# A change to a kernel

A Trainium2 kernel in raw Bass for eight cores. Each change is traced through the code before it is run; then its result is given, and at the end why.

## The inputs

From the reference program:

~~~python
D_MODEL = 1024
BATCH = 1
SEQ = 512
DEPTH = 1
MEM_LEN = 256
N_BRANCH = 3
CONV_WIDTH = D_MODEL // 2
CONV_TAPS = 3
SSM_WIDTH = D_MODEL // 2
SSM_GROUP = 16
SSM_GROUPS = SSM_WIDTH // SSM_GROUP
SSM_STATE = 64
XATTN_HEADS = 4
XATTN_HEAD_DIM = 128
XATTN_WIDTH = XATTN_HEADS * XATTN_HEAD_DIM
D_FF = 4 * D_MODEL
GATE_COLS = N_BRANCH * D_MODEL
IN_COLS = GATE_COLS + 3 * CONV_WIDTH + SSM_WIDTH + XATTN_WIDTH
ALPHA = (2.0 * DEPTH) ** 0.25
BETA = (8.0 * DEPTH) ** -0.25
LN_EPS = 1e-5
DT_MIN = 1e-3
DT_MAX = 1e-1
kernel_name = "hybrid_gated_conv_s5_xattn_deepnorm"
~~~

The reference program's inputs, by name, type and shape, before any split over the cores:

~~~text
x: float32 [1, 512, 1024]
mem: float32 [1, 256, 1024]
w_in: float32 [1, 1024, 5632]
b_gate: float32 [1, 3072]
conv_w: float32 [1, 3, 512]
w_conv_out: float32 [1, 512, 1024]
ssm_lam_re: float32 [1, 32, 64]
ssm_lam_im: float32 [1, 32, 64]
ssm_log_dt: float32 [1, 32]
ssm_b_re: float32 [1, 32, 64, 16]
ssm_b_im: float32 [1, 32, 64, 16]
ssm_c_re: float32 [1, 32, 16, 64]
ssm_c_im: float32 [1, 32, 16, 64]
ssm_d: float32 [1, 512]
w_glu: float32 [1, 512, 2048]
w_kv: float32 [1, 1024, 1024]
w_xattn_out: float32 [1, 512, 1024]
w_out: float32 [1, 1024, 1024]
ln1_g: float32 [1, 1024]
ln1_b: float32 [1, 1024]
w_up: float32 [1, 1024, 4096]
b_up: float32 [1, 4096]
w_down: float32 [1, 4096, 1024]
b_down: float32 [1, 1024]
ln2_g: float32 [1, 1024]
ln2_b: float32 [1, 1024]
~~~

## The kernel

This version passes the check below. Parts that the changes do not touch are left out, as marked.

~~~python
import math
from collections import namedtuple
from contextlib import ExitStack
import numpy as np
import concourse.bass as bass
from concourse import mybir
F32 = mybir.dt.float32
F32R = mybir.dt.float32r
I32 = mybir.dt.int32
ALU = mybir.AluOpType
ACT = mybir.ActivationFunctionType
AX = mybir.AxisListType
CORES = 8
P = 128
S, D, M = 512, 1024, 256
OWN = S // CORES
PREFIX = S - OWN
HALF = D // 2
KD = D // P
CW = D // 2
CB = CW // P
HEADS = CB
MT = M // P
GCH, NST = 16, 64
PAIRS = CW // GCH // 2
BP = PAIRS // CB
CHUNK = P
CHUNKS = S // CHUNK
LAST0 = 3 * CHUNK
OWN0 = PREFIX
D_FF = 4 * D
FP = D_FF // D
ALPHA = 2.0 ** 0.25
EPS = 1e-5
SCALE = float(P) ** -0.5
GATE_COLS = 3 * D
CONV_COL, U_COL, Q_COL = GATE_COLS, GATE_COLS + 3 * CW, GATE_COLS + 4 * CW
UNIT = 2048
SLOTS = 10
PARTS = [("x0", 1), ("u0", 1), ("x1", 1), ("u1", 1), ("ch", 4), ("g0", 4), ("g1", 4), ("bq", 4), ("mem", 1), ("kv", 4),
         ("g2", 4), ("conv", 2), ("xo", 2), ("glub", 2), ("glua", 2), ("out", 4), ("up", 4 * FP), ("down", 4 * FP)]
FIRST = {}
N_UNITS = 0
for _name, _n in PARTS:
    FIRST[_name] = N_UNITS
    N_UNITS += _n
U_ROOM, MEM_ROOM, KV_ROOM = SLOTS, SLOTS + 1, SLOTS + 3
ROOMS = {FIRST["glub"]: U_ROOM, FIRST["glua"]: MEM_ROOM, FIRST["glua"] + 1: MEM_ROOM + 1, FIRST["up"] + 4: KV_ROOM}
N_PLACES = SLOTS + len(ROOMS)
PLACE = []
# ... lines 51 to 54 left out
HALF_UNIT = UNIT // 2
UNDER_WAY = 3
FEW_UNDER_WAY = [*range(FIRST["g2"], FIRST["glub"]), *range(FIRST["up"] + 12, FIRST["down"] + 4)]
SPLIT_BUFS = 3
SPLIT_UNITS = [FIRST["u1"]] + [FIRST["ch"] + i for i in range(4)] + [FIRST["kv"] + i for i in range(4)]
N_DVE_HALVES = 2 * 5
BU_AT = 4
WARM = 3
DIRECT = [n for n in range(N_UNITS) if n not in SPLIT_UNITS + [FIRST["x0"], FIRST["x1"], FIRST["mem"]]]
def used(n):
    return DIRECT.index(n) + 1
def half_of(name, kt):
    if name == "u1":
        return kt // 2
    return 2 * SPLIT_UNITS.index(FIRST[name]) + kt
LAM_RE, LAM_IM, LOG_DT = 0, PAIRS, 2 * PAIRS
B_RE = 3 * PAIRS
B_IM = B_RE + PAIRS * GCH
D_SKIP = B_IM + PAIRS * GCH
TAPS = D_SKIP + CB
B_UP = TAPS + 3 * CB
N_PARAMS = B_UP + D_FF // P
B_DOWN, LN_ROWS = 6, 8
BIAS_GROUPS, BIAS_ROWS = 4, 8
GROUP = P // BIAS_GROUPS
PICK = 2 * 2 * OWN
UNREAD = {ACT.Exp: 41, ACT.Gelu_apprx_tanh: 42, ACT.Sigmoid: 43, ACT.Sqrt: 44}
MAGIC = 1.5 * 2.0 ** 23
LOG2E = 1.0 / math.log(2.0)
LN2_HI, LN2_LO = 0.693359375, math.log(2.0) - 0.693359375
TWO_PI_1 = 6.28125
TWO_PI_2 = round((2 * math.pi - TWO_PI_1) * 2 ** 19) / 2.0 ** 19
TWO_PI_3 = 2 * math.pi - TWO_PI_1 - TWO_PI_2
ANGLE_MAX = 1.0e5
TURN = 2 * 3.1415925
DT, MAG, ANG, TURNS, T1, T2, T3, T4, KR, KI, RDEN, A128R, A128I, A64R, A64I = range(15)
SIN, COS = range(2)
SEMAPHORES = """
    ident_ready steps_ready rates_in params_in c_in bias_in
    unit_used half_used hi_ready lo_ready kv_lo first_hi first_lo x_hi x_lo xo_ready mem_hi mem_lo
    u_out k_out k_T kT_out v_out bt_done bt_out uo_T uo_out e_done e_out m_done m_read acc_used
    c_out cz_ready cz_T conv_read z_ready bq_out bq_T bqT_out bu_done bu_read
    gates_out scores_done neg_max exps_done probs_ready probs_T pT_out o_done o_out
    states_ready y_done y_ready ys_ready gb_out merged m_T mT_out
    gain_done gain_out ln_stats ln_mixed var_ready sd_ready x1_ready x1_T x1T_out
    hpre_ready h_T relu_act h_ready result_ready
    angles sines bd_ready powers_ready mag_ready zeros_ready marks_ready pick_ready bias_hi bias_ready taps_done quarter_ready alpha_ready mixers_ready c_ready
    dve_chain pool_chain
""".split()
def build(nc, xu_in, xT_in, mem_in, units_in, halves_in, quarters_in, params_in, c_in, bias_in, out):
    with ExitStack() as stack:
        def sbuf(name, *dims, dt=F32):
            return stack.enter_context(nc.sbuf_tensor(name, [P, *dims], dt))
        def two_turns(first, then, n):
            with nc.sbuf_tensor(first, [P, n], F32R) as parts:
                pass
            return parts, sbuf(then, n)
        def part(region, at, *dims):
            n = int(np.prod(dims))
            flat = region[:, at:at + n]
            if len(dims) == 1:
                return flat
            names = "abcd"[:len(dims)]
            return flat.rearrange(f"p ({' '.join(names)}) -> p {' '.join(names)}", **dict(zip(names[1:], dims[1:])))
        KS = KD // 2
        W1 = PAIRS * (OWN + 1)
        N_DECAYS = 4 * W1
        ring = sbuf("ring", SLOTS, UNIT)
        x_parts, x_room = two_turns("x_parts", "x_room", N_DECAYS + 2 * KD * M)
        w_parts, split_room = two_turns("w_parts", "split_room", 2 * SPLIT_BUFS * HALF_UNIT)
        u_room = sbuf("u_room", CHUNKS * CW)
        x0_parts, kv_room = two_turns("x0_parts", "kv_room", 2 * MT * CW)
        mixers = sbuf("mixers", 2, P)
        powers = sbuf("powers", 2 * PAIRS * CHUNK)
# ... lines 129 to 142 left out
        small = sbuf("small", 64)
        alpha_I = sbuf("alpha_I", P)
        ps = stack.enter_context(nc.psum_tensor("ps", [P, 8, 512], F32))
        xh, xl = (part(x_parts, i * KS * S, KS, S) for i in range(2))
        x3h, x3l = (part(x_parts, 2 * KS * S + i * KS * P, KS, P) for i in range(2))
        E = [part(x_room, c * PAIRS * CHUNK, PAIRS, CHUNK) for c in range(2)]
# ... lines 149 to 154 left out
        w_hi = [part(w_parts, i * HALF_UNIT, HALF_UNIT) for i in range(SPLIT_BUFS)]
        w_lo = [part(w_parts, (SPLIT_BUFS + i) * HALF_UNIT, HALF_UNIT) for i in range(SPLIT_BUFS)]
# ... lines 157 to 164 left out
        C = part(split_room, next(late), 2, PAIRS, 2 * GCH)
# ... lines 166 to 179 left out
        angle = [part(x_room, 2 * KS * (S + P), PAIRS, CHUNK), pw[1]]
# ... lines 181 to 184 left out
        BT = part(bu_room, 0, 2, CB, P)
# ... lines 186 to 197 left out
        s = namedtuple("Semaphores", SEMAPHORES)(*[stack.enter_context(nc.semaphore(n)) for n in SEMAPHORES])
        def several(name, n):
            return [stack.enter_context(nc.semaphore(f"{name}{i}")) for i in range(n)]
        unit_in, first_in = several("unit_in", N_PLACES), several("first_in", 4)
        last_in, out_in = several("last_in", 5), several("out_in", 2)
        WARM_BANK = 7
        U_BANK, C_BANK, H_BANK, CZ_BANK, UO_BANK, BT_BANK = 0, 4, 5, 4, 0, (0, 1)
        E_BANK, M_BANK, BU_BANK, B_BANK, Q_BANK, BQT_BANK = (0, 1), (2, 4), 2, 6, 7, 0
        K_BANK, V_BANK, KT_BANK, S_BANK, PT_BANK, O_BANK = (1, 6), (7, 0), (1, 7), 0, 7, 0
        GATE_BANK, YA_BANK, Y_BANK, YC_BANK, GA_BANK, GB_BANK = (6, 5, 5), 2, 3, 4, 5, 1
        MT_BANK, OUT_BANK, GAIN_BANK, LN_BANK, X1T_BANK = 7, 6, (0, 3, 4, 0), (7, 1), 5
        UP_BANK, HT_BANK, DOWN_BANK = (0, 1, 3, 6), ((7, 5), (4, 0)), 2
        def bank(i):
            return ps[:, i, :]
        def states_of(first, n):
            return ps[:, first:first + 2, :].rearrange("p a n -> p (a n)").rearrange("p (q n) -> p q n", n=n)[:, 0:PAIRS, :]
        def bu_of(c):
            return ps[:, BU_BANK:BU_BANK + BP, c * CB * OWN:(c + 1) * CB * OWN].rearrange("p a (b t) -> p b a t", t=OWN)
        def by_pair(a):
            return a.rearrange("p (b a) t -> p b a t", a=BP)
        def raw_half(n, i):
            return places[PLACE[n]][:, i * HALF_UNIT:(i + 1) * HALF_UNIT]
        def first_x(kt):
            return raw_half(kt // 2, kt % 2)[:, 0:S]
        def first_w(kt):
            return raw_half(kt // 2, kt % 2)[:, S:S + CW]
        def first_x_cols(cols):
            return ring[:, 0:2, :].rearrange("p a (t n) -> p a t n", t=2)[:, :, :, cols]
        def by_load(a):
            return a.rearrange("p (a t) n -> p a t n", a=2)
        def raw_kts(n, cols):
            return places[PLACE[n]].rearrange("p (t n) -> p t n", n=cols)
        def landed(engine, n):
            if n in (FIRST["x0"], FIRST["u0"]):
                for kt in range(KS):
                    engine.wait_ge(first_in[kt], 16)
            else:
                engine.wait_ge(unit_in[PLACE[n]], 16 * PLACE[2:n + 1].count(PLACE[n]))
        block = stack.enter_context(nc.Block())
        @block.tensor
        def _(pe):
            def unit(n):
                landed(pe, n)
                return places[PLACE[n]]
            def transpose(dst, src):
                return pe.transpose(dst, src, ident)
            def own_x(kt):
                return xo[:, kt, :]
            def mm3(dst, lhs, rhs, start, stop):
                pe.matmul(dst, lhs[0], rhs[0], start=start, stop=False)
                pe.matmul(dst, lhs[0], rhs[1], start=False, stop=False)
                return pe.matmul(dst, lhs[1], rhs[0], start=False, stop=stop)
            def split_half(i):
                if i < N_DVE_HALVES:
                    pe.wait_ge(s.lo_ready, i + 1)
                else:
                    pe.wait_ge(s.kv_lo, i - N_DVE_HALVES + 1)
                return w_hi[i % SPLIT_BUFS], w_lo[i % SPLIT_BUFS]
            def cut(parts, at):
                return [a[:, at] for a in parts]
            def halves(b, rows, w, start, stop):
                for h in range(2):
                    last = pe.matmul(ps[h * OWN:(h + 1) * OWN, b, :], rows, w[:, h * HALF:(h + 1) * HALF], start=start, stop=stop)
                return last
            def add_rows(b, row, start, stop):
                g, q = divmod(row // 2, 2)
                rows = slice(g * GROUP, g * GROUP + BIAS_ROWS)
                pick = picks[row >= 4][rows, q * P:(q + 1) * P]
                return pe.matmul(bank(b), pick, biases[rows], start=start, stop=stop)
            def stream(name, b, rows, kts, first=0, bias=None, start=True, end=True):
                if bias is not None:
                    add_rows(b, bias, True, False)
                for kt in range(kts):
                    n = FIRST[name] + first + kt // 2
                    if n == N_UNITS - 1 and kt % 2:
                        for i in range(2):
                            pe.wait_ge(last_in[3 + i], 16)
                            cols = slice(i * HALF // 2, (i + 1) * HALF // 2)
                            w = raw_half(n, 1)[:, i * HALF:(i + 1) * HALF]
                            for h in range(2):
                                last = pe.matmul(ps[h * OWN:(h + 1) * OWN, b, cols], rows(kt), w[:, h * HALF // 2:(h + 1) * HALF // 2],
                                                 start=False, stop=i == 1)
                        last.then_inc(s.unit_used, 1)
                        return last
                    if n >= N_UNITS - 2:
                        pe.wait_ge(last_in[kt - kts + 4], 16)
                        w = raw_half(n, kt % 2)
                    else:
                        w = unit(n)[:, (kt % 2) * D:(kt % 2 + 1) * D]
                    last = halves(b, rows(kt), w, kt == 0 and start and bias is None, kt == kts - 1 and end)
                    if kt % 2:
                        last.then_inc(s.unit_used, 1)
                return last
            pe.wait_ge(s.bd_ready, 1)
            for i in range(WARM):
                pe.matmul(ps[:, WARM_BANK, 0:2 * P], bd_room[:, 0:P], bd_room[:, 0:2 * P], start=True, stop=True)
            for kt in range(KS // 2):
                pe.wait_ge(first_in[kt], 16)
                x_rows, w = first_x(kt), first_w(kt)
                for a in range(CHUNKS):
                    pe.matmul(bank(U_BANK + a), x_rows[:, a * P:(a + 1) * P], w, start=kt == 0, stop=False)
            for kt in range(KS // 2):
                pe.wait_ge(s.first_lo, 2 * kt + 2)
                for a in range(CHUNKS):
                    last = mm3(bank(U_BANK + a), (x0h[:, kt, a * P:(a + 1) * P], x0l[:, kt, a * P:(a + 1) * P]),
                               cut(u0_parts, slice(kt * CW, (kt + 1) * CW)), False, False)
            last.then_inc(s.unit_used, 1)
            for kt in range(KS):
                if kt % 2 == 0:
                    pe.wait_ge(s.x_lo, kt // 2 + 1)
                    w = split_half(half_of("u1", kt))
                for a in range(CHUNKS):
                    last = mm3(bank(U_BANK + a), (xh[:, kt, a * P:(a + 1) * P], xl[:, kt, a * P:(a + 1) * P]),
                               cut(w, slice(kt % 2 * CW, (kt % 2 + 1) * CW)), False, kt == KS - 1)
                if kt % 2:
                    last.then_inc(s.half_used, 1)
            pe.wait_ge(s.x_lo, 3)
            for kt in range(KD):
                w = split_half(half_of("ch", kt))
                rows = (x3h[:, kt, :], x3l[:, kt, :]) if kt < KS else (xh[:, kt - KS, LAST0:], xl[:, kt - KS, LAST0:])
                for i, b in enumerate((C_BANK, H_BANK)):
                    last = mm3(bank(b), rows, cut(w, slice(i * CW, (i + 1) * CW)), kt == 0, kt == KD - 1)
                last.then_inc(s.half_used, 1)
            pe.wait_ge(s.ident_ready, 2)
            pe.wait_ge(s.xo_ready, 2)
            pe.wait_ge(s.pick_ready, 1)
            pe.wait_ge(s.bias_ready, 1)
            stream("g0", GATE_BANK[0], own_x, KD, bias=0)
            pe.wait_ge(s.cz_ready, 1)
# ... lines 327 to 359 left out
            for kt in range(KD):
# ... lines 361 to 366 left out
                if kt % 2:
                    last.then_inc(s.unit_used, 1)
            pe.wait_ge(s.bq_out, 2)
            pe.wait_ge(s.bt_out, 2)
            for i in range(4):
                last = transpose(ps[:, BQT_BANK, i * P:(i + 1) * P], bq_rows[:, i * P:(i + 1) * P])
            last.then_inc(s.bq_T, 1)
            pe.wait_ge(s.mem_lo, 2)
            pe.wait_ge(s.bqT_out, 1)
            for kt in range(KD):
                w = split_half(half_of("kv", kt))
                rows = (mem_h[:, kt, :], mem_l[:, kt, :])
                for mt in range(MT):
                    for i, b in enumerate((K_BANK, V_BANK)):
                        last = mm3(bank(b[mt]), cut(rows, slice(mt * P, (mt + 1) * P)), cut(w, slice(i * CW, (i + 1) * CW)),
                                   kt == 0, kt == KD - 1)
                last.then_inc(s.half_used, 1)
                if kt == BU_AT:
                    pe.wait_ge(s.m_read, CHUNKS - 1)
# ... lines 386 to 419 left out
            def read_out(first, end):
                for q in range(first, end):
                    b, at = divmod(q, BP)
                    dst = ps[at * 2 * GCH:(at + 1) * 2 * GCH, Y_BANK, b * OWN:(b + 1) * OWN]
                    pe.matmul(dst, C[:, 0, q, :], state_r[:, q, :], start=True, stop=False)
                    last = pe.matmul(dst, C[:, 1, q, :], state_i[:, q, :], start=False, stop=True)
                return last
# ... lines 427 to 441 left out
            def gain_rows(i):
                add_rows(GAIN_BANK[i], LN_ROWS + 2 * i, True, True).then_inc(s.gain_done, 1)
# ... lines 444 to 455 left out
            def tile_of(rows, kt):
                h, nb = divmod(kt, 4)
                return rows[:, nb * P + h * OWN:nb * P + (h + 1) * OWN]
            stream("out", OUT_BANK, lambda kt: tile_of(mT, kt), KD, start=False)
            add_rows(DOWN_BANK, B_DOWN, True, False)
            def mix_stats(n):
                pe.wait_ge(s.mixers_ready, 3)
                pe.matmul(ps[:, LN_BANK[n], 0:2], avg, eps, start=True, stop=False)
                pe.wait_ge(s.ln_stats, n + 1)
                pe.matmul(ps[:, LN_BANK[n], 0:2], avg, mv, start=False, stop=True)
                pe.matmul(ps[:, LN_BANK[n], 2:3], diff, mv[:, 0:1], start=True, stop=True).then_inc(s.ln_mixed, 1)
# ... lines 467 to 476 left out
            def turn_up(p):
                pe.wait_ge(s.hpre_ready, p + 1)
                if p >= 2:
                    pe.wait_ge(s.h_ready, p - 1)
                for i in range(4):
                    last = transpose(ps[:, HT_BANK[p % 2][i // 2], (i % 2) * P:(i % 2 + 1) * P], hpre[:, p % 2, i * P:(i + 1) * P])
                last.then_inc(s.h_T, 1)
            def up(p):
                stream("up", UP_BANK[p], lambda kt: tile_of(x1T, kt), KD, first=4 * p)
            def down(p):
                pe.wait_ge(s.h_ready, p + 1)
                return stream("down", DOWN_BANK, lambda kt: tile_of(hT[:, p], kt), KD, first=4 * p, start=False, end=p == FP - 1)
            up(0)
            for p in range(1, FP):
                up(p)
                turn_up(p - 1)
            down(0)
            turn_up(FP - 1)
            for p in range(1, FP):
                down(p)
            mix_stats(1)
        @block.sync
        def _(sp):
            def freed(n):
                if n in DIRECT:
                    sp.wait_ge(s.unit_used, used(n))
                if n in SPLIT_UNITS:
                    i = 2 * (SPLIT_UNITS.index(n) + 1)
                    sp.wait_ge(s.lo_ready if i <= N_DVE_HALVES else s.kv_lo, i if i <= N_DVE_HALVES else i - N_DVE_HALVES)
                if n in (FIRST["x0"], FIRST["u0"]):
                    sp.wait_ge(s.unit_used, used(FIRST["u0"]))
                if n in (FIRST["x0"], FIRST["u0"], FIRST["x1"]):
                    sp.wait_ge(s.xo_ready, 2)
                    sp.wait_ge(s.x_lo, 3)
                if n == FIRST["mem"]:
                    sp.wait_ge(s.mem_lo, 2)
            for kt in range(KS):
                sp.dma_start(raw_half(kt // 2, kt % 2), xu_in[kt]).then_inc(first_in[kt], 16)
            sp.dma_start(params[:, :B_RE], params_in[:, :B_RE]).then_inc(s.rates_in, 16)
            streamed = 0
            for n in range(2, N_UNITS):
                before = [i for i in range(n) if PLACE[i] == PLACE[n]]
                if before:
                    freed(before[-1])
                elif PLACE[n] == U_ROOM:
                    sp.wait_ge(s.acc_used, 1)
                elif PLACE[n] in (MEM_ROOM, MEM_ROOM + 1):
                    sp.wait_ge(s.half_used, 2 * len(SPLIT_UNITS))
                elif PLACE[n] == KV_ROOM:
                    sp.wait_ge(s.o_done, 1)
                if n == FIRST["x1"]:
                    src = xT_in
# ... lines 529 to 533 left out
                if n in FEW_UNDER_WAY:
                    landed(sp, n - UNDER_WAY)
                if n >= N_UNITS - 2:
                    if n == N_UNITS - 2:
                        for i in range(2):
                            sp.dma_start(raw_half(n, i), halves_in[i]).then_inc(last_in[i], 16)
                    else:
                        sp.dma_start(raw_half(n, 0), halves_in[2]).then_inc(last_in[2], 16)
                        for i in range(2):
                            sp.dma_start(raw_half(n, 1)[:, i * HALF:(i + 1) * HALF], quarters_in[i]).then_inc(last_in[3 + i], 16)
                else:
                    sp.dma_start(places[PLACE[n]], src).then_inc(unit_in[PLACE[n]], 16)
                if n == FIRST["u1"]:
                    sp.dma_start(params[:, B_RE:], params_in[:, B_RE:]).then_inc(s.params_in, 16)
            for i in range(2):
                sp.wait_ge(s.result_ready, i + 1)
                half = slice(i * HALF // 2, (i + 1) * HALF // 2)
                sp.dma_start(out[:, half], res[:, half]).then_inc(out_in[i], 16)
            for i in range(2):
                sp.wait_ge(out_in[i], 16)
        @block.gpsimd
        def _(pool):
            links = [0]
            def link(ins):
                ins.then_inc(s.pool_chain, 1)
                links[0] += 1
                pool.wait_ge(s.pool_chain, links[0])
            pool.memset(bd_room[:], 0.0).then_inc(s.bd_ready, 1)
            pool.memset(quarter[:, SIN:SIN + 1], 0.0).then_inc(s.quarter_ready, 1)
            pool.memset(quarter[:, COS:COS + 1], TURN / 4).then_inc(s.quarter_ready, 1)
            pool.memset(raw_bias, 0.0).then_inc(s.zeros_ready, 1)
            pool.wait_ge(s.zeros_ready, 1)
# ... lines 566 to 571 left out
            landed(pool, FIRST["x0"])
            pool.tensor_copy(by_load(xo[:, 0:KS, :]), first_x_cols(slice(OWN0, S))).then_inc(s.xo_ready, 1)
            landed(pool, FIRST["x1"])
            pool.tensor_copy(xo[:, KS:KD, :], raw_kts(FIRST["x1"], S)[:, :, OWN0:]).then_inc(s.xo_ready, 1)
            pool.wait_ge(s.ident_ready, 2)
            pool.tensor_scalar(alpha_I[:], ident, ALPHA, None, ALU.mult).then_inc(s.alpha_ready, 1)
            def spread(pick):
                pool.tensor_copy(pick.rearrange("p (a t) -> p a t", t=OWN), picked.unsqueeze(2).broadcast_to([P, 4, OWN])).then_inc(s.pick_ready, 1)
# ... lines 580 to 585 left out
            pool.memset(mags[:, :, 0:1], 0.0).then_inc(s.mag_ready, 1)
            pool.wait_ge(s.half_used, 2 * len(SPLIT_UNITS))
            link(pool.memset(C, 0.0))
            pool.wait_ge(s.c_in, 16)
            for c in range(2):
                for g in range(2):
                    h = slice(g * NST, (g + 1) * NST)
                    pool.tensor_copy(C[h, c, :, g * GCH:(g + 1) * GCH], c_in_rows[h, c]).then_inc(s.c_ready, 1)
            pool.wait_ge(s.c_ready, 4)
            for h in range(2):
                link(pool.tensor_tensor(avg[:, h * OWN:(h + 1) * OWN], ident[:, 0:OWN], ident[:, OWN:P], ALU.add))
            link(pool.tensor_scalar(avg, avg, 0.5, None, ALU.mult))
            pool.tensor_tensor(diff, ident, avg, ALU.subtract).then_inc(s.mixers_ready, 1)
            pool.memset(eps[:, 0:1], 0.0).then_inc(s.mixers_ready, 1)
            pool.memset(eps[:, 1:2], EPS).then_inc(s.mixers_ready, 1)
        @block.scalar
        def _(act):
            act.wait_ge(s.zeros_ready, 1)
            for g in range(BIAS_GROUPS):
                act.dma_start(raw_bias[g * GROUP:g * GROUP + BIAS_ROWS], bias_in[g]).then_inc(s.bias_in, 16)
            def copy(dst, src, done):
                act.activation(dst, src, ACT.Copy).then_inc(done, 1)
            def load_table(func):
                unread = UNREAD[func]
                act.activation(small[:, unread:unread + 1], ident[:, 0:1], func)
            def split_hi(first, end):
                for i in range(first, end):
                    n = SPLIT_UNITS[i // 2]
                    if i % 2 == 0:
                        landed(act, n)
                    if i >= SPLIT_BUFS:
                        act.wait_ge(s.half_used, i - SPLIT_BUFS + 1)
                    copy(w_hi[i % SPLIT_BUFS], raw_half(n, i % 2), s.hi_ready)
            for kt in range(KS // 2):
                act.wait_ge(first_in[KS // 2 + kt], 16)
                copy(x0h[:, kt, :], first_x(KS // 2 + kt), s.first_hi)
                copy(u0_parts[0][:, kt * CW:(kt + 1) * CW], first_w(KS // 2 + kt), s.first_hi)
            landed(act, FIRST["x1"])
            for i in range(2):
                copy(xh[:, 2 * i:2 * i + 2, :], raw_kts(FIRST["x1"], S)[:, 2 * i:2 * i + 2, :], s.x_hi)
                if i == 0:
                    split_hi(0, 1)
            split_hi(1, 2)
            copy(by_load(x3h), first_x_cols(slice(LAST0, S)), s.x_hi)
            act.wait_ge(s.unit_used, used(FIRST["u0"]))
            split_hi(2, N_DVE_HALVES)
            act.wait_ge(s.bias_in, 16 * BIAS_GROUPS)
            act.activation(biases[:], raw_bias, ACT.Copy, scale=-1.0).then_inc(s.bias_hi, 1)
            act.wait_ge(s.half_used, half_of("u1", KS - 1) + 1)
            act.wait_ge(s.bd_ready, 2)
            for a in range(CHUNKS - 1):
                copy(u[:, a, :], bank(U_BANK + a), s.u_out)
            copy(u[0:OWN, CHUNKS - 1, :], ps[0:OWN, U_BANK + CHUNKS - 1, :], s.u_out)
            copy(uOwn[OWN:P, :], ps[OWN:P, U_BANK + CHUNKS - 1, :], s.u_out)
            act.wait_ge(s.half_used, half_of("ch", KD - 1) + 1)
            copy(c_rows, bank(C_BANK), s.c_out)
            act.wait_ge(s.quarter_ready, 2)
            for i, (c, turns) in enumerate(((SIN, TURN), (COS, -TURN))):
                act.wait_ge(s.angles, i + 1)
                act.activation(phases[:, c], angle[c][:, :, 0:OWN + 1], ACT.Sin, bias=quarter[:, c:c + 1], scale=turns).then_inc(s.sines, 1)
                act.activation(late_phases[c], angle[c][:, :, OWN + 1:], ACT.Sin, bias=quarter[:, c:c + 1], scale=turns).then_inc(s.sines, 1)
            def gate(g):
                act.wait_ge(s.unit_used, used(FIRST[f"g{g}"] + 3))
                act.activation(sg[g], bank(GATE_BANK[g]), ACT.Sigmoid).then_inc(s.gates_out, 1)
            gate(0)
            gate(1)
            for e in range(2 * CB):
                c, b = divmod(e, CB)
                act.wait_ge(s.e_done, e + 1)
                copy(E[c][:, b * BP:(b + 1) * BP, :].rearrange("p q n -> p (q n)"), bank(E_BANK[e % 2]), s.e_out)
            for c in range(2):
                act.wait_ge(s.bt_done, c + 1)
                copy(BT[:, c].rearrange("p b n -> p (b n)"), bank(BT_BANK[c]), s.bt_out)
            act.wait_ge(s.unit_used, used(FIRST["bq"] + 3))
            copy(bq_rows[:, 0:CW // 2], ps[:, B_BANK, 0:CW // 2], s.bq_out)
            copy(bq_rows[:, CW // 2:CW], ps[:, Q_BANK, 0:CW // 2], s.bq_out)
            split_hi(N_DVE_HALVES, N_DVE_HALVES + 1)
            act.wait_ge(s.bq_T, 1)
            copy(bqT, bank(BQT_BANK), s.bqT_out)
            split_hi(N_DVE_HALVES + 1, N_DVE_HALVES + SPLIT_BUFS)
            split_hi(N_DVE_HALVES + SPLIT_BUFS, 2 * len(SPLIT_UNITS))
            act.wait_ge(s.half_used, 2 * len(SPLIT_UNITS))
            act.dma_start(c_in_rows, c_in).then_inc(s.c_in, 16)
            for mt in range(MT):
                copy(k_rows[:, mt, :], bank(K_BANK[mt]), s.k_out)
            for mt in range(MT):
                copy(v[:, mt, :], bank(V_BANK[mt]), s.v_out)
            act.wait_ge(s.k_T, 1)
            for i in range(2):
                copy(kT[:, 2 * i:2 * i + 2, :].rearrange("p h m -> p (h m)"), bank(KT_BANK[i]), s.kT_out)
            act.wait_ge(s.ident_ready, 2)
            load_table(ACT.Exp)
# ... lines 678 to 689 left out
            load_table(ACT.Sigmoid)
            act.wait_ge(s.unit_used, used(FIRST["glub"] + 1))
            act.activation(sg[3], bank(GB_BANK), ACT.Sigmoid).then_inc(s.gb_out, 1)
            def gain_copy(i):
                act.wait_ge(s.gain_done, i + 1)
                scale = 1.0 if i % 2 else -0.5
                act.activation(gains[:, i, :], bank(GAIN_BANK[i]), ACT.Copy, scale=scale).then_inc(s.gain_out, 1)
            gain_copy(0)
            gain_copy(1)
# ... lines 699 to 702 left out
            def sqrt_var(n):
                act.wait_ge(s.var_ready, n + 1)
                act.activation(sd, ve, ACT.Sqrt).then_inc(s.sd_ready, 1)
# ... lines 706 to 709 left out
            def copy_up(p):
                act.wait_ge(s.unit_used, used(FIRST["up"] + 4 * p + 3))
                if p >= 2:
                    act.wait_ge(s.h_T, p - 1)
                copy(hpre[:, p % 2, :], bank(UP_BANK[p]), s.hpre_ready)
            def relu_up(p):
                act.wait_ge(s.h_T, p + 1)
                if p:
                    act.wait_ge(s.h_ready, p)
                for nb in range(2):
                    for h in range(2):
                        at = nb * P + h * OWN
                        c = B_UP + p * KD + 4 * h + nb
                        act.activation(relu[:, at:at + OWN], ps[:, HT_BANK[p % 2][0], at:at + OWN], ACT.Relu,
                                       bias=params[:, c:c + 1]).then_inc(s.relu_act, 1)
# ... lines 725 to 731 left out
        def _(dve):
            links = [0]
            def link(ins):
                ins.then_inc(s.dve_chain, 1)
                links[0] += 1
                dve.wait_ge(s.dve_chain, links[0])
            def tt(dst, a, b, op):
                link(dve.tensor_tensor(dst, a, b, op))
            def sv(i):
                return sm[:, i, :]
            def vexp(dst, src):
                c, n, r, bits = sv(T1), sv(T2), sv(T3), smi[:]
                link(dve.tensor_scalar(c, src, -104.0, 89.0, ALU.max, ALU.min))
                link(dve.tensor_scalar(n, c, LOG2E, MAGIC, ALU.mult, ALU.add))
                link(dve.tensor_scalar(n, n, MAGIC, None, ALU.subtract))
                link(dve.scalar_tensor_tensor(r, n, -LN2_HI, c, ALU.mult, ALU.add))
                link(dve.scalar_tensor_tensor(r, n, -LN2_LO, r, ALU.mult, ALU.add))
                link(dve.tensor_scalar(n, n, -127.0, 128.0, ALU.max, ALU.min))
                link(dve.tensor_scalar(bits, n, 127.0, None, ALU.add))
                link(dve.tensor_scalar(bits, bits, 23, None, ALU.logical_shift_left))
                link(dve.tensor_scalar(c, r, 1.0 / math.factorial(7), None, ALU.mult))
                for k in (6, 5, 4, 3, 2, 1):
                    link(dve.scalar_tensor_tensor(c, c, 1.0 / math.factorial(k), r, ALU.add, ALU.mult))
                link(dve.scalar_tensor_tensor(dst, c, 1.0, bits.bitcast(F32), ALU.add, ALU.mult))
            lr, li, ld = (params[:, c:c + PAIRS] for c in (LAM_RE, LAM_IM, LOG_DT))
            for kt in range(KS // 2):
                dve.wait_ge(s.first_hi, 2 * kt + 1)
                dve.tensor_tensor(x0l[:, kt, :], first_x(KS // 2 + kt), x0h[:, kt, :].bitcast(F32), ALU.subtract).then_inc(s.first_lo, 1)
                dve.wait_ge(s.first_hi, 2 * kt + 2)
                cols = slice(kt * CW, (kt + 1) * CW)
                dve.tensor_tensor(u0_parts[1][:, cols], first_w(KS // 2 + kt), u0_parts[0][:, cols].bitcast(F32),
                                  ALU.subtract).then_inc(s.first_lo, 1)
            dve.wait_ge(s.rates_in, 16)
            vexp(sv(DT), ld)
            tt(sv(ANG), li, sv(DT), ALU.mult)
            link(dve.tensor_scalar(sv(ANG), sv(ANG), -ANGLE_MAX, ANGLE_MAX, ALU.max, ALU.min))
            link(dve.tensor_scalar(sv(T1), sv(ANG), 1.0 / (2 * math.pi), MAGIC, ALU.mult, ALU.add))
            link(dve.tensor_scalar(sv(T1), sv(T1), MAGIC, None, ALU.subtract))
            for piece in (TWO_PI_1, TWO_PI_2, TWO_PI_3):
                link(dve.scalar_tensor_tensor(sv(ANG), sv(T1), -piece, sv(ANG), ALU.mult, ALU.add))
            link(dve.tensor_scalar(sv(TURNS), sv(ANG), 1.0 / (2 * math.pi), None, ALU.mult))
            def split_lo(first, end, done=s.lo_ready):
                for i in range(first, end):
                    dve.wait_ge(s.hi_ready, i + 1)
                    dve.tensor_tensor(w_lo[i % SPLIT_BUFS], raw_half(SPLIT_UNITS[i // 2], i % 2), w_hi[i % SPLIT_BUFS].bitcast(F32),
                                      ALU.subtract).then_inc(done, 1)
            def split_kv(first, end):
                split_lo(N_DVE_HALVES + first, N_DVE_HALVES + end, s.kv_lo)
            for i in range(2):
                dve.wait_ge(s.x_hi, i + 1)
                dve.tensor_tensor(xl[:, 2 * i:2 * i + 2, :], raw_kts(FIRST["x1"], S)[:, 2 * i:2 * i + 2, :],
                                  xh[:, 2 * i:2 * i + 2, :].bitcast(F32), ALU.subtract).then_inc(s.x_lo, 1)
                split_lo(i, i + 1)
            dve.wait_ge(s.x_hi, 3)
            dve.tensor_tensor(by_load(x3l), first_x_cols(slice(LAST0, S)), by_load(x3h.bitcast(F32)), ALU.subtract).then_inc(s.x_lo, 1)
            dve.wait_ge(s.params_in, 16)
            dve.wait_ge(s.ident_ready, 2)
            dve.wait_ge(s.steps_ready, 1)
            table = [P, PAIRS, CHUNK]
            each_step = steps.unsqueeze(1).broadcast_to(table)
            tt(angle[SIN], each_step, sv(TURNS).unsqueeze(2).broadcast_to(table), ALU.mult)
            link(dve.tensor_scalar(angle[COS], angle[SIN], MAGIC, MAGIC, ALU.add, ALU.subtract))
            split_lo(2, 3)
            dve.tensor_tensor(angle[SIN], angle[SIN], angle[COS], ALU.subtract).then_inc(s.angles, 1)
            dve.wait_ge(s.angles, 1)
            dve.scalar_tensor_tensor(angle[COS], angle[SIN], -1.0, angle[SIN], ALU.mult, ALU.max).then_inc(s.angles, 1)
            split_lo(3, N_DVE_HALVES)
            marks = ident.rearrange("p (g j) -> p g j", g=BIAS_GROUPS)[:, :, 0:BIAS_ROWS]
            by_place = small[:, 48:48 + BIAS_ROWS]
            link(dve.tensor_reduce(by_place, marks.rearrange("p g j -> p j g"), axis=AX.X, op=ALU.add))
            by_part = by_place.rearrange("p (q t h) -> p q t h", q=2, t=2)
            for q in range(2):
                dve.tensor_tensor(picked[:, 2 * q:2 * q + 2], by_part[:, q, 0], by_part[:, q, 1], ALU.add).then_inc(s.marks_ready, 1)
            link(dve.tensor_reduce(is_lo, by_part[:, :, 1], axis=AX.XY, op=ALU.add))
            dve.wait_ge(s.bias_hi, 1)
            dve.scalar_tensor_tensor(biases[:], biases[:].bitcast(F32), is_lo, raw_bias, ALU.mult, ALU.add).then_inc(s.bias_ready, 1)
            dve.wait_ge(s.c_out, 1)
            dve.tensor_tensor(cz_rows, c_rows, bank(H_BANK), ALU.mult).then_inc(s.cz_ready, 1)
            tt(sv(T4), lr, sv(DT), ALU.mult)
            vexp(sv(MAG), sv(T4))
            link(dve.memset(pw[0][:, :, 0:1], 1.0))
            link(dve.tensor_copy(pw[0][:, :, 1], sv(MAG)))
            m = 1
            while m < CHUNK - 1:
                n = min(m, CHUNK - 1 - m)
                tt(pw[0][:, :, m + 1:m + n + 1], pw[0][:, :, 1:n + 1], pw[0][:, :, m:m + 1].broadcast_to([P, PAIRS, n]), ALU.mult)
                m += n
            dve.wait_ge(s.sines, 4)
            for c, out_c in ((SIN, 1), (COS, 0)):
                link(dve.tensor_tensor(pw[out_c][:, :, 0:OWN + 1], pw[0][:, :, 0:OWN + 1], phases[:, c], ALU.mult))
                link(dve.tensor_tensor(pw[out_c][:, :, OWN + 1:], pw[0][:, :, OWN + 1:], late_phases[c], ALU.mult))
            dve.memset(small[:, 40:41], 0.0).then_inc(s.powers_ready, 1)
            dve.wait_ge(s.cz_T, 1)
            czT = bank(CZ_BANK).rearrange("p (b t) -> p b t", t=P)
# ... lines 826 to 829 left out
            dve.tensor_copy(uT[:].rearrange("p b t -> p (b t)"), ps[:, UO_BANK, 0:CB * OWN]).then_inc(s.uo_out, 1)
            tt(sv(T1), lr, lr, ALU.mult)
            tt(sv(T2), li, li, ALU.mult)
            tt(sv(T1), sv(T1), sv(T2), ALU.add)
            link(dve.reciprocal(sv(RDEN), sv(T1)))
            ar, ai = (pw[c][:, :, 1] for c in range(2))
            link(dve.tensor_scalar(sv(T1), ar, -1.0, None, ALU.add))
            tt(sv(KR), sv(T1), lr, ALU.mult)
            tt(sv(T2), ai, li, ALU.mult)
# ... lines 839 to 869 left out
            for k in (1, 2):
                tt(cy[:, 1], cz[:, :, k:OWN + k], tap[k], ALU.mult)
                tt(cy[:, 0], cy[:, 0], cy[:, 1], ALU.add)
            dve.memset(small[:, 46:47], 0.0).then_inc(s.taps_done, 1)
            def split_mem():
                landed(dve, FIRST["mem"])
                dve.wait_ge(s.half_used, half_of("ch", KD - 1) + 1)
                for i in range(2):
                    at = slice(i * KS, (i + 1) * KS)
                    dve.tensor_copy(mem_h[:, at, :], raw_kts(FIRST["mem"], M)[:, at, :]).then_inc(s.mem_hi, 1)
                for i in range(2):
                    dve.wait_ge(s.mem_hi, i + 1)
                    at = slice(i * KS, (i + 1) * KS)
                    dve.tensor_tensor(mem_l[:, at, :], raw_kts(FIRST["mem"], M)[:, at, :], mem_h[:, at, :].bitcast(F32),
                                      ALU.subtract).then_inc(s.mem_lo, 1)
            dve.wait_ge(s.m_done, 1)
            mr, mi = (states_of(M_BANK[c], CHUNKS * GCH).rearrange("p q (a c) -> p q a c", c=GCH) for c in range(2))
# ... lines 887 to 928 left out
            def flat(a):
                return a.rearrange("p q t -> p (q t)")
# ... lines 931 to 938 left out
            dve.tensor_tensor(state_r, state_r, tmp64, ALU.subtract)
            dve.scalar_tensor_tensor(state_i, ti, -1.0, tr, ALU.mult, ALU.subtract).then_inc(s.states_ready, 1)
            dve.wait_ge(s.scores_done, 1)
            link(dve.tensor_reduce(rmax, bank(S_BANK).rearrange("p (a m) -> p a m", m=M), axis=AX.X, op=ALU.max))
            dve.tensor_scalar(nmax, rmax, -SCALE, None, ALU.mult).then_inc(s.neg_max, 1)
            dve.wait_ge(s.exps_done, 2)
            link(dve.reciprocal(rinv, rsum))
            link(dve.tensor_scalar(probs[:, 0, :], probs[:, 0, :], rinv[:, 0:1], None, ALU.mult))
            dve.tensor_scalar(probs[:, 1, :], probs[:, 1, :], rinv[:, 1:2], None, ALU.mult).then_inc(s.probs_ready, 1)
            dve.wait_ge(s.y_done, 1)
            for b in range(CB):
                dve.scalar_tensor_tensor(cy[:, 0, b, :], uT[:, b, :], params[:, D_SKIP + b:D_SKIP + b + 1],
                                         ps[:, Y_BANK, b * OWN:(b + 1) * OWN], ALU.mult, ALU.add).then_inc(s.y_ready, 1)
            m0, m1, m2 = (mm[:, i, :] for i in range(3))
            dve.wait_ge(s.unit_used, used(FIRST["conv"] + 1))
            dve.wait_ge(s.gates_out, 3)
            dve.wait_ge(s.y_done, 1)
            tt(m0, bank(YA_BANK), sg[0], ALU.mult)
            dve.wait_ge(s.unit_used, used(FIRST["xo"] + 1))
            tt(m1, bank(YC_BANK), sg[2], ALU.mult)
            tt(m0, m0, m1, ALU.add)
            dve.wait_ge(s.gb_out, 1)
            tt(m1, sg[1], sg[3], ALU.mult)
            dve.wait_ge(s.unit_used, used(FIRST["glua"] + 1))
            tt(m2, bank(GA_BANK), m1, ALU.mult)
            dve.tensor_tensor(m0, m0, m2, ALU.add).then_inc(s.merged, 1)
            def norm(n, row, gain, dst, done, pieces):
# ... lines 966 to 976 left out
                for i in range(pieces):
                    at = slice(i * HALF // pieces, (i + 1) * HALF // pieces)
                    dve.scalar_tensor_tensor(dst[:, at], dst[:, at], ry, gains[:, gain + 1, at], ALU.mult, ALU.add).then_inc(done, 1)
            dve.wait_ge(s.unit_used, used(FIRST["out"] + 3))
            dve.wait_ge(s.gain_out, 2)
            norm(0, bank(OUT_BANK), 0, x1, s.x1_ready, 2)
            for p in range(FP):
# ... lines 984 to 993 left out
                dve.tensor_tensor(hT[:, p, :], relu, relu, ALU.mult).then_inc(s.h_ready, 1)
            dve.wait_ge(s.unit_used, used(N_UNITS - 1))
            norm(1, bank(DOWN_BANK), 2, res, s.result_ready, 2)
def layout(x, mem, w_in, b_gate, conv_w, w_conv_out, ssm_lam_re, ssm_lam_im, ssm_log_dt, ssm_b_re, ssm_b_im, ssm_c_re,
           ssm_c_im, ssm_d, w_glu, w_kv, w_xattn_out, w_out, ln1_g, ln1_b, w_up, b_up, w_down, b_down, ln2_g, ln2_b):
    def k_units(w, per, cols):
        return w.reshape(-1, per, P, cols).transpose(0, 2, 1, 3).reshape(-1, P, UNIT)
    win = w_in[0]
# ... lines 1002 to 1009 left out
    def states(a):
        return a.reshape(PAIRS, 2, NST, -1).transpose(1, 2, 0, 3).reshape(P, -1)
# ... lines 1012 to 1031 left out
def program(nc, shapes):
    aps = {f"{name}_in": nc.dram_tensor(f"in_{name}", list(shape), F32, kind="ExternalInput").ap() for name, shape in shapes.items()}
    out = nc.dram_tensor("out", [P, HALF], F32, kind="ExternalOutput").ap()
    build(nc, **aps, out=out)
# ... lines 1036 to 1050 left out
~~~

## The check

Each version is built for the chip and then run in the instruction-level simulator with its race detector on. The run must end, and the outputs must be finite and agree with the reference within bounds. A version can fail by a data race, a semaphore race, a deadlock, NaN or inf, wrong values, a read of memory that it has not written, or a refusal by the build. The simulator fills memory that was never written with NaN and refuses most reads of bytes that still belong to an earlier tile.

## Change 1, to the kernel above

~~~diff
--- before.py
+++ after.py
@@ -91,7 +91,7 @@
 SIN, COS = range(2)
 SEMAPHORES = """
     ident_ready steps_ready rates_in params_in c_in bias_in
-    unit_used half_used hi_ready lo_ready kv_lo first_hi first_lo x_hi x_lo xo_ready mem_hi mem_lo
+    unit_used half_used hi_ready lo_ready kv_lo first_hi first_lo u1_hi u1_lo x_hi x_lo xo_ready mem_hi mem_lo
     u_out k_out k_T kT_out v_out bt_done bt_out uo_T uo_out e_done e_out m_done m_read acc_used
     c_out cz_ready cz_T conv_read z_ready bq_out bq_T bqT_out bu_done bu_read
     gates_out scores_done neg_max exps_done probs_ready probs_T pT_out o_done o_out
@@ -305,7 +305,13 @@
             for kt in range(KS):
                 if kt % 2 == 0:
                     pe.wait_ge(s.x_lo, kt // 2 + 1)
-                    w = split_half(half_of("u1", kt))
+                    if kt == 0:
+                        pe.wait_ge(s.u1_lo, 1)
+                        w = w_hi[0], w_lo[0]
+                    else:
+                        w = split_half(half_of("u1", kt))
+                if kt == 1:
+                    pe.wait_ge(s.u1_lo, 2)
                 for a in range(CHUNKS):
                     last = mm3(bank(U_BANK + a), (xh[:, kt, a * P:(a + 1) * P], xl[:, kt, a * P:(a + 1) * P]),
                                cut(w, slice(kt % 2 * CW, (kt % 2 + 1) * CW)), False, kt == KS - 1)
@@ -623,8 +629,11 @@
             landed(act, FIRST["x1"])
             for i in range(2):
                 copy(xh[:, 2 * i:2 * i + 2, :], raw_kts(FIRST["x1"], S)[:, 2 * i:2 * i + 2, :], s.x_hi)
-                if i == 0:
-                    split_hi(0, 1)
+            landed(act, FIRST["u1"])
+            for i in range(2):
+                cols = slice(i * CW, (i + 1) * CW)
+                copy(w_hi[0][:, cols], raw_half(FIRST["u1"], 0)[:, cols], s.u1_hi)
+            act.activation(small[:, 47:48], small[:, 47:48], ACT.Copy).then_inc(s.hi_ready, 1)
             split_hi(1, 2)
             copy(by_load(x3h), first_x_cols(slice(LAST0, S)), s.x_hi)
             act.wait_ge(s.unit_used, used(FIRST["u0"]))
@@ -642,6 +651,8 @@
             act.wait_ge(s.quarter_ready, 2)
             for i, (c, turns) in enumerate(((SIN, TURN), (COS, -TURN))):
                 act.wait_ge(s.angles, i + 1)
+                if i == 0:
+                    act.activation(angle[COS], angle[SIN], ACT.Abs).then_inc(s.angles, 1)
                 act.activation(phases[:, c], angle[c][:, :, 0:OWN + 1], ACT.Sin, bias=quarter[:, c:c + 1], scale=turns).then_inc(s.sines, 1)
                 act.activation(late_phases[c], angle[c][:, :, OWN + 1:], ACT.Sin, bias=quarter[:, c:c + 1], scale=turns).then_inc(s.sines, 1)
             def gate(g):
@@ -763,13 +774,6 @@
                                   ALU.subtract).then_inc(s.first_lo, 1)
             dve.wait_ge(s.rates_in, 16)
             vexp(sv(DT), ld)
-            tt(sv(ANG), li, sv(DT), ALU.mult)
-            link(dve.tensor_scalar(sv(ANG), sv(ANG), -ANGLE_MAX, ANGLE_MAX, ALU.max, ALU.min))
-            link(dve.tensor_scalar(sv(T1), sv(ANG), 1.0 / (2 * math.pi), MAGIC, ALU.mult, ALU.add))
-            link(dve.tensor_scalar(sv(T1), sv(T1), MAGIC, None, ALU.subtract))
-            for piece in (TWO_PI_1, TWO_PI_2, TWO_PI_3):
-                link(dve.scalar_tensor_tensor(sv(ANG), sv(T1), -piece, sv(ANG), ALU.mult, ALU.add))
-            link(dve.tensor_scalar(sv(TURNS), sv(ANG), 1.0 / (2 * math.pi), None, ALU.mult))
             def split_lo(first, end, done=s.lo_ready):
                 for i in range(first, end):
                     dve.wait_ge(s.hi_ready, i + 1)
@@ -781,21 +785,33 @@
                 dve.wait_ge(s.x_hi, i + 1)
                 dve.tensor_tensor(xl[:, 2 * i:2 * i + 2, :], raw_kts(FIRST["x1"], S)[:, 2 * i:2 * i + 2, :],
                                   xh[:, 2 * i:2 * i + 2, :].bitcast(F32), ALU.subtract).then_inc(s.x_lo, 1)
-                split_lo(i, i + 1)
+                if i == 0:
+                    for j in range(2):
+                        dve.wait_ge(s.u1_hi, j + 1)
+                        cols = slice(j * CW, (j + 1) * CW)
+                        dve.tensor_tensor(w_lo[0][:, cols], raw_half(FIRST["u1"], 0)[:, cols], w_hi[0][:, cols].bitcast(F32),
+                                          ALU.subtract).then_inc(s.u1_lo, 1)
+                else:
+                    split_lo(1, 2)
             dve.wait_ge(s.x_hi, 3)
             dve.tensor_tensor(by_load(x3l), first_x_cols(slice(LAST0, S)), by_load(x3h.bitcast(F32)), ALU.subtract).then_inc(s.x_lo, 1)
             dve.wait_ge(s.params_in, 16)
             dve.wait_ge(s.ident_ready, 2)
             dve.wait_ge(s.steps_ready, 1)
+            tt(sv(ANG), li, sv(DT), ALU.mult)
+            link(dve.tensor_scalar(sv(ANG), sv(ANG), -ANGLE_MAX, ANGLE_MAX, ALU.max, ALU.min))
+            link(dve.tensor_scalar(sv(T1), sv(ANG), 1.0 / (2 * math.pi), MAGIC, ALU.mult, ALU.add))
+            link(dve.tensor_scalar(sv(T1), sv(T1), MAGIC, None, ALU.subtract))
+            for piece in (TWO_PI_1, TWO_PI_2, TWO_PI_3):
+                link(dve.scalar_tensor_tensor(sv(ANG), sv(T1), -piece, sv(ANG), ALU.mult, ALU.add))
+            link(dve.tensor_scalar(sv(TURNS), sv(ANG), 1.0 / (2 * math.pi), None, ALU.mult))
             table = [P, PAIRS, CHUNK]
             each_step = steps.unsqueeze(1).broadcast_to(table)
             tt(angle[SIN], each_step, sv(TURNS).unsqueeze(2).broadcast_to(table), ALU.mult)
+            split_lo(2, 4)
             link(dve.tensor_scalar(angle[COS], angle[SIN], MAGIC, MAGIC, ALU.add, ALU.subtract))
-            split_lo(2, 3)
+            split_lo(4, N_DVE_HALVES)
             dve.tensor_tensor(angle[SIN], angle[SIN], angle[COS], ALU.subtract).then_inc(s.angles, 1)
-            dve.wait_ge(s.angles, 1)
-            dve.scalar_tensor_tensor(angle[COS], angle[SIN], -1.0, angle[SIN], ALU.mult, ALU.max).then_inc(s.angles, 1)
-            split_lo(3, N_DVE_HALVES)
             marks = ident.rearrange("p (g j) -> p g j", g=BIAS_GROUPS)[:, :, 0:BIAS_ROWS]
             by_place = small[:, 48:48 + BIAS_ROWS]
             link(dve.tensor_reduce(by_place, marks.rearrange("p g j -> p j g"), axis=AX.X, op=ALU.add))
~~~

### Trace

1. Hunks, in order.
- SEMAPHORES gains `u1_hi` and `u1_lo`.
- PE, u1 loop: kt 0 waits `u1_lo` 1 and uses `w_hi[0], w_lo[0]`; kt 1 waits `u1_lo` 2; kt 2 still calls `split_half`.
- ACT: both `xh` copies come first, then half 0 of u1 in two column pieces on `u1_hi`, then a one-column activation on `small[:, 47:48]` that raises `hi_ready`, then `split_hi(1, 2)`.
- ACT, before the sines: `Abs` from `angle[SIN]` into `angle[COS]`, raising `angles`.
- DVE: the ANG/TURNS block moves below the `x3l` split.
- DVE: half 0 is split in two pieces on `u1_lo`; `split_lo(1, 2)` follows; the later calls are `split_lo(2, 4)` and `split_lo(4, N_DVE_HALVES)`; the DVE abs and its `angles` wait are gone.

2. ACT, half 0. `landed(act, FIRST["u1"])` precedes the copies, so the raw bytes have arrived. The pieces are columns 0..511 and 512..1023 of the 1024 in HALF_UNIT, so all of `w_hi[0]` is written. This is the first use of buffer 0, and no earlier reader in the ring of three needs a wait. The second `raw_half(n, 0)` consumer, `split_hi(1, 2)`, has i = 1, skips `landed` because i is odd, and relies on the explicit one just above.

3. DVE, half 0. It waits `u1_hi` 1 then 2, each before subtracting the same columns, and raises `u1_lo` to 1 and 2. The PE at kt 0 reads columns 0..511 after `u1_lo` 1, and at kt 1 reads columns 512..1023 after 2. Both semaphores have one incrementing engine and matching pieces. This handoff holds.

4. Does `hi_ready` still count correctly? Half 0 used to supply one increment. The activation on column 47 supplies it, giving 1; `split_hi(1, 2)` gives 2; `split_hi(2, 10)` carries it to 10. DVE `split_lo(i)` waits i + 1, so half 9 waits 10. The count agrees.

5. That same activation reads `small[:, 47:48]`. Who writes column 47? Printed writers are 40 and 46 (DVE memsets), 41 to 44 (table loads) and 48 to 55 (`by_place`). None covers 47. The views defined in the left-out lines 129 to 197 and the pool lines 566 to 571 might, so the printed code alone does not settle whether the byte is fresh. It is a serious candidate for a read of unwritten memory; its value goes nowhere but back into column 47.

6. Does `lo_ready` still count correctly? Its increments come only from `split_lo` with the default `done`; `split_kv` passes `s.kv_lo`. Before: (0,1), (1,2), (2,3), (3,10), ten in total. After: `split_lo(1, 2)` gives 1, `split_lo(2, 4)` gives 2 and 3, `split_lo(4, 10)` adds six, ending at 9. Half 0 raises `u1_lo` instead, and no stand-in increment exists on the DVE side as it does for `hi_ready`.

7. Who waits on it? `split_half(i)` does `pe.wait_ge(s.lo_ready, i + 1)` for i below 10. By hand:
- u1 kt 2: `half_of` = 1, waits 2. Half 1 brings it to 1; half 2 brings it to 2. The PE gets through one split late.
- Can half 2 be made meanwhile? `split_hi` for i = 2 needs no `half_used`, but ACT waits `unit_used` for u0, which the PE raised before the u1 loop. Yes. DVE reaches half 2 after `x_hi` 3, the parameter waits and the angle table, none of which needs the PE at kt 2.
- Half 3 needs `half_used` 1, raised at kt 1 after half 0. It gives `lo_ready` 3, which the PE wants for half 2.
- Middle, half 5: the PE waits 6, met by the split of half 6. Its hi part waits `half_used` 4, raised after half 3. It is available.
- Last, half 9: `half_of("ch", 7)` = 2 * 1 + 7 = 9, so the PE waits 10. The split of half 9 leaves the value at 9.

8. Can anything later supply the tenth? The remaining splits, the kv ones, raise `kv_lo`. No other printed line names `lo_ready` as a target. The PE stops before the last ch matmuls, with `half_used` at 9.

9. Followers. ACT drains u after `half_used` 2 and then waits `half_used` 10 for `c_rows`; it stops. DVE passes the marks work and stops at `c_out` 1. SP stops at whichever comes first of a `freed` wait for ch's last unit (i = 10, `lo_ready` 10) or an earlier unit freed by later PE work. The pool cannot pass its printed wait for `half_used` 18. No engine can free another.

10. Could half 1's late release be a data fault too? The wait is stricter than needed by one, so no PE read precedes its split. SP's `freed(u1)` waits `lo_ready` 2, reached after half 2 and hence, in DVE's chained order of splits, with half 1 also counted. No early overwrite comes from it.

11. The angle hunk. The DVE subtract reads `angle[COS]` and raises `angles` to 1. ACT waits 1 before `Abs` writes `angle[COS]`, raising 2, and waits 2 before the COS sine reads it. The second increment cannot arrive before the first, since ACT issues it after its own wait. DVE's later writes to `pw[1]`, the same region, follow `sines` 4. max(-a, a) and Abs agree. In any case ACT stops in front of this, at `c_rows`.

12. The moved ANG block reads `li` and `sv(DT)`. `rates_in` was waited on earlier and vexp's last write of DT is linked. T1 is rewritten after vexp through links. `split_lo(2, 4)` between the table and the MAGIC rounding touches neither. The move is sound.

13. Weighing. The certain fault on the printed lines is the missing tenth `lo_ready` increment: the PE waits for 10 while the total is 9, on every schedule. The column 47 read would be met sooner if no hidden line writes it, but that rests on unseen code. The forecast is a deadlock at the last half of ch, with an unwritten read as the rival.

Verdict before the run: it deadlocks (chance of passing: 2 in 100).

### Result

The version read memory that it had not written, or went out of bounds.

~~~text
RuntimeError: Attempt to read data for sbuf tensor small (id: 32) accessed memory that's uninitialized
~~~

## Trying a fix

Step 5 names the candidate: the activation on `small[:, 47:48]` reads the unwritten bytes reported for `small`. Steps 6 to 8 find a fault behind it, nine `lo_ready` increments for a wait of 10. Both counts need half 0's own increment; its second piece can give each.

~~~diff
--- before.py
+++ after.py
@@ -312,5 +312,5 @@
                         w = split_half(half_of("u1", kt))
                 if kt == 1:
-                    pe.wait_ge(s.u1_lo, 2)
+                    pe.wait_ge(s.lo_ready, 1)
                 for a in range(CHUNKS):
                     last = mm3(bank(U_BANK + a), (xh[:, kt, a * P:(a + 1) * P], xl[:, kt, a * P:(a + 1) * P]),
@@ -633,6 +633,5 @@
             for i in range(2):
                 cols = slice(i * CW, (i + 1) * CW)
-                copy(w_hi[0][:, cols], raw_half(FIRST["u1"], 0)[:, cols], s.u1_hi)
-            act.activation(small[:, 47:48], small[:, 47:48], ACT.Copy).then_inc(s.hi_ready, 1)
+                copy(w_hi[0][:, cols], raw_half(FIRST["u1"], 0)[:, cols], (s.u1_hi, s.hi_ready)[i])
             split_hi(1, 2)
             copy(by_load(x3h), first_x_cols(slice(LAST0, S)), s.x_hi)
@@ -788,8 +787,8 @@
                 if i == 0:
                     for j in range(2):
-                        dve.wait_ge(s.u1_hi, j + 1)
+                        dve.wait_ge((s.u1_hi, s.hi_ready)[j], 1)
                         cols = slice(j * CW, (j + 1) * CW)
                         dve.tensor_tensor(w_lo[0][:, cols], raw_half(FIRST["u1"], 0)[:, cols], w_hi[0][:, cols].bitcast(F32),
-                                          ALU.subtract).then_inc(s.u1_lo, 1)
+                                          ALU.subtract).then_inc((s.u1_lo, s.lo_ready)[j], 1)
                 else:
                     split_lo(1, 2)
~~~

No instruction touches column 47 now. The first piece of half 0 raises `u1_hi` and `u1_lo`, the second `hi_ready` and `lo_ready`, so both totals are again 10 and each `i + 1` wait means half i. The PE holds `u1_lo` 1 before kt 0 and `lo_ready` 1 before kt 1. A remaining risk is the moved angle work and `Abs` on views defined in left-out lines; the printed waits order them. Chance of passing: 88 in 100.

The patched version passed the check.

The run confirms the patched handoffs in the simulator; the version was not run on a chip. The patch cures the fault and adds no order: piece 0 still releases kt 0 and piece 1 kt 1. It gives up only the stand-in activation. "No instruction touches column 47 now" guesses at left-out lines; no printed one does. "Both totals are again 10" holds as a total only for `lo_ready`: `hi_ready` stands at 10 after half 9 and ends at 18, since the kv halves raise it too, and change 1 had left that count right. The moved angle block and `Abs` passed along with it, but no run tested them alone.

## Why change 1 failed

The rule comes from the check: an operand such as this activation's must have been written before it is read, even if its value is never used. Before the change `hi_ready` for half 0 came from the copy into `w_hi[0]`, whose source had landed, so no scratch column was needed as an input.

On a chip (not run) this read alone would likely do no harm: the stale value goes only back into column 47, which no other printed line reads. The same version would still hang there, by the separate `lo_ready` count.

The trace in hindsight. Step 5 found the right line and listed the writers correctly, then left the byte open because of hidden views. Step 13 ranked it as a "rival". The printed code tips the balance: the neighbouring single columns are sinks, written by a memset or from `ident[:, 0:1]` in `load_table`, whereas this line alone reads its own column, and the change adds no initialiser with it. Order also mattered, as step 13 itself noted: ACT issues the read before `split_hi(1, 2)` and every later half, and the PE cannot reach its wait for 10 without those halves, so a fault there ends the run first.

The second fault holds on a recount: `lo_ready` gets 1 + 2 + 6 = 9 increments against `pe.wait_ge(s.lo_ready, i + 1)` at i = 9, with `half_used` at 9. The failing run never reached it. The patched version supplies the tenth increment in the same patch, so no run showed the deadlock by itself.

Step 2 misstates one thing: `split_hi(1, 2)` reads `raw_half(n, 1)`, not half 0; its reliance on the explicit `landed` stands.

To carry over. When a change adds a dummy instruction only to raise a semaphore, check that its input operand already has a writer, because an in-place copy of a fresh scratch column is itself an unwritten read. Rank such a read by where its engine meets it, before a deadlock that comes later.
